# A change to a kernel

A Trainium2 kernel in raw Bass. Each change is traced through the code before it is run; then its result is given, and at the end why.

## The inputs

From the reference program:

~~~python
D_MODEL = 1024
BATCH = 1
SEQ = 1024
DEPTH = 1
CHUNK = 64
Q_BLOCK = 128
EPS = 1e-6
DA_HEADS = 4
DA_HEAD_DIM = 64
DA_V_DIM = 2 * DA_HEAD_DIM
DA_WIDTH = DA_HEADS * DA_V_DIM
ALIBI_MAX = 8.0
RET_HEADS = 4
RET_QK_DIM = 64
RET_V_DIM = 128
RET_WIDTH = RET_HEADS * RET_V_DIM
MIX_WIDTH = DA_WIDTH + RET_WIDTH
DA_Q_COLS = DA_HEADS * 2 * DA_HEAD_DIM
DA_K_COLS = DA_HEADS * 2 * DA_HEAD_DIM
DA_V_COLS = DA_WIDTH
RET_Q_COLS = RET_HEADS * RET_QK_DIM
RET_K_COLS = RET_HEADS * RET_QK_DIM
RET_V_COLS = RET_WIDTH
RET_G_COLS = RET_WIDTH
IN_COLS = DA_Q_COLS + DA_K_COLS + DA_V_COLS + RET_Q_COLS + RET_K_COLS + RET_V_COLS + RET_G_COLS
MOE_GROUPS = 4
MOE_EXPERTS_PER_GROUP = 8
MOE_EXPERTS = MOE_GROUPS * MOE_EXPERTS_PER_GROUP
MOE_TOP_K = 2
MOE_HIDDEN = 512
MOE_BLOCK = 128
N_MIXERS = 4
D_FF = 4 * D_MODEL
RMS_EPS = 1e-6
CONV_KERNEL = 31
SHORT_CONV = 3
FOX_HEADS = 16
FOX_HEAD_DIM = D_MODEL // FOX_HEADS
GLA_HEADS = 4
GLA_DK = D_MODEL // 2
GLA_DV = D_MODEL
def setup_inputs(seed=0):
    out = dict(first_inputs(seed))
    for name, value in second_inputs(seed + 1).items():
        if name != "x":
            out[name + "_2"] = value
    return out
def setup_inputs(seed=0):
    import zlib
    import numpy as np
    out = dict(_drawn_inputs(seed))
    spreads = {}
    factors = {'da_lambda_q2': 8.0,
     'router_group_b': 4.538,
     'router_expert_b': 3.091,
     'a_b_in_2': 4.532,
     'a_ln_b_2': 5.151,
     'a_b_out_2': 3.086}
    for name, (base, spread) in spreads.items():
        noise = np.random.default_rng([zlib.crc32(name.encode()), seed]).standard_normal(out[name].shape)
        drawn = base * np.exp(spread * noise) if base else spread * noise
        out[name] = __import__('jax').numpy.asarray(drawn.astype(out[name].dtype))
    for name, factor in factors.items():
        out[name] = (out[name] * factor).astype(out[name].dtype)
    return out
~~~

## The kernel

This version passes the check below. Parts that the changes do not touch are left out, as marked.

~~~python
import math
from contextlib import ExitStack
import numpy as np
import concourse.bass as bass
from concourse import mybir
F32 = mybir.dt.float32
F16 = mybir.dt.float16
BF16 = mybir.dt.bfloat16
I32 = mybir.dt.int32
ALU = mybir.AluOpType
ACT = mybir.ActivationFunctionType
AX = mybir.AxisListType
P = 128
S = 1024
D = 1024
TT = S // P
KT = D // P
# ... lines 18 to 22 left out
NE = 32
# ... lines 24 to 29 left out
WS = 64.0
IWS = 1.0 / WS
UC = 512
UK = 4
SLOTS = 4
# ... lines 35 to 74 left out
    def __init__(self, engine, sem, base=0):
        self.engine, self.sem, self.n, self.base = engine, sem, 0, base
# ... lines 77 to 80 left out
def build(nc, a, out):
    with ExitStack() as ctx:
        def sb(name, cols, dt=F32, rows=P):
            return ctx.enter_context(nc.sbuf_tensor(name, [rows, cols], dt))
        def sem(name):
            return ctx.enter_context(nc.semaphore(name))
        H = sb("resid", TT * D)[:, :].rearrange("p (t d) -> p t d", t=TT)
        XTF = sb("xt", 2 * KT * S // 2)
        XH = XTF[:, 0:4096].bitcast(F16).rearrange("p (k t) -> p k t", k=KT)
        XL = XTF[:, 4096:8192].bitcast(F16).rearrange("p (k t) -> p k t", k=KT)
        stage = sb("stage", SLOTS * UK * UC)
        split = sb("split", SLOTS * 2 * UK * UC, F16)
        AR = sb("arena", 12288)
# ... lines 94 to 128 left out
        over_e = cols[0:1, 146:146 + NOVER + 1].bitcast(I32)
        n_over = cols[0:1, 162:163].bitcast(I32)
        rw = Z[:, 0:288]
        rwh = Z[:, 288:432].bitcast(F16)
        rwl = Z[:, 432:576].bitcast(F16)
        rb = Z[:, 576:612]
        gm = Z[:, 1280:2304]
        WORK = AR[:, 8192:12288]
        y = [AR[:, 8192 + 1024 * i:9216 + 1024 * i] for i in range(2)]
        hbuf = AR[:, 10240:10752]
        tbuf = AR[:, 10752:11264]
        sig = AR[:, 11264:11776]
        hTh = AR[:, 11776:12032].bitcast(F16).rearrange("p (k t) -> p k t", k=4)
        hTl = AR[:, 12032:12288].bitcast(F16).rearrange("p (k t) -> p k t", k=4)
        XG = [XTF[:, 1024 * i:1024 * i + 1024] for i in range(2)]
        xeh = [XTF[:, 2048 + 1024 * i:2560 + 1024 * i].bitcast(F16).rearrange("p (k t) -> p k t", k=KT)
               for i in range(2)]
# ... lines 146 to 151 stand in the diff
        cconv = Z[:, 0:288]
        cw = cconv[:, 0:248].rearrange("p (k j) -> p k j", k=KT)
        cb, lng, lnb, b_in = cconv[:, 248:256], cconv[:, 256:264], cconv[:, 264:272], cconv[:, 272:288]
        U = AR[:, 0:KT * (PAD + S)].rearrange("p (k t) -> p k t", k=KT)
        prod = [AR[:, 8448 + 512 * i:8960 + 512 * i] for i in range(4)]
        silu = [AR[:, 10496 + 512 * i:11008 + 512 * i] for i in range(3)]
        av = [junk[:, 512 * i:512 * i + 512] for i in range(2)]
        sv = [xn[:, 0, 512 * i:512 * i + 512] for i in range(2)]
        mean, rdev, var = xn[:, 0, :], xn[:, 1, :], junk[:, :]
        bo = gm
        HTh = AR[:, 0:2048].bitcast(F16).rearrange("p (k t) -> p k t", k=4)
        HTl = AR[:, 2048:4096].bitcast(F16).rearrange("p (k t) -> p k t", k=4)
        relu = [AR[:, 4096 + 512 * i:4608 + 512 * i] for i in range(2)]
        relu2 = [AR[:, 5120 + 512 * i:5632 + 512 * i] for i in range(2)]
        xn_rows = nc.dram_tensor("xn_rows", (S, D), F32, kind="Internal").ap()
        y_rows = nc.dram_tensor("y_rows", ((BLK_MAX + 1) * P, D), F32, kind="Internal").ap()
        x2_rows = nc.dram_tensor("x2_rows", (TT, P, D), F32, kind="Internal").ap()
        PS = ctx.enter_context(nc.psum_tensor("ps", [P, 4, 512], F32))
        PT = ctx.enter_context(nc.psum_tensor("pt", [P, 4, 512], F32))
        def tpair(par):
            return PT[:, 2 * par:2 * par + 2, :].rearrange("p b (k c) -> p (b k) c", k=4)
        def wstage(s):
            return stage[:, s * 2048:(s + 1) * 2048] if s < SLOTS else AR[:, (s - 4) * 2048:(s - 3) * 2048]
        def whi(s):
            if s < SLOTS:
                return split[:, s * 4096:s * 4096 + 2048]
            return AR[:, 4096 + (s - 4) * 2048:4096 + (s - 4) * 2048 + 1024].bitcast(F16)
        def wlo(s):
            if s < SLOTS:
                return split[:, s * 4096 + 2048:(s + 1) * 4096]
            return AR[:, 4096 + (s - 4) * 2048 + 1024:4096 + (s - 3) * 2048].bitcast(F16)
        QR = AR[:, 0:2048].rearrange("p (t s) -> p t s", t=2)
        KR = AR[:, 2048:4096].rearrange("p (t s) -> p t s", t=2)
        VR = AR[:, 4096:8192].rearrange("p (t v) -> p t v", t=TT)
        SG = AR[:, 8192:12288].rearrange("p (t v) -> p t v", t=TT)
        Qh, Ql, Kh, Kl = [AR[:, 2048 * i:2048 * i + 2048].bitcast(F16).rearrange("p (h s) -> p h s", h=NH)
                          for i in range(4)]
        V = AR[:, 8192:12288].rearrange("p (t v) -> p t v", t=TT)
        s_const = sem("const_loaded")
        s_misc = sem("tables_loaded")
# ... lines 192 to 197 stand in the diff
        s_free = [sem(f"bank_free{i}") for i in range(4)]
        s_std = sem("norm_std")
        s_xn = sem("norm_xn")
        s_tr = sem("norm_transposed")
        s_xh = sem("xt_hi")
        s_xl = sem("xt_lo")
        s_dve = sem("dve_step")
        s_act = sem("act_step")
        s_sig = sem("gate_sigmoid")
        s_rsc = sem("ret_scores")
        s_rm = sem("ret_masked")
        s_rst = sem("ret_state")
        s_ro = sem("ret_out")
        s_rss = sem("ret_std")
        s_rmix = sem("ret_mix")
        s_lam = sem("lambda")
# ... lines 214 to 231 left out
        s_rd = sem("router_diff")
        s_slots = sem("slots_known")
        s_gx = [sem(f"x_gathered{i}") for i in range(2)]
        s_zero = sem("zero_tile")
        s_cleared = sem("overflow_rows_cleared")
        s_sc = sem("unit_scaled")
        s_seen = sem("wait_seen")
        s_ix = sem("index_column")
        s_xt = sem("x_transposed")
        s_xeh = sem("x_hi")
        s_xel = sem("x_lo")
        s_g = sem("gate_done")
        s_u = sem("up_done")
        s_es = sem("expert_sigmoid")
        s_t = sem("gate_silu")
        s_h = sem("hidden")
# ... lines 248 to 253 stand in the diff
        s_yg = [sem(f"y_gathered{i}") for i in range(4)]
        s_cmb = sem("combined")
        s_x2 = sem("second_input")
        s_x2s = sem("second_input_stored")
        s_ox = sem("over_rows_gathered")
        s_oix = sem("over_index_column")
        s_ow = sem("over_unit_landed")
        s_ou = sem("over_unit_used")
        s_ot = sem("over_transposed")
        s_oc = sem("over_copied")
        s_os = sem("over_sigmoid")
        s_og = sem("over_silu")
        s_oh = sem("over_hidden")
        s_oy = sem("over_output")
        s_oys = sem("over_stored")
        s_tab = sem("conv_tables_loaded")
# ... lines 270 to 293 left out
        def load_unit(eng, n):
            s, r = n % SLOTS, n // SLOTS
            if r:
                eng.wait_ge(s_wh[s], r)
                eng.wait_ge(s_wo[s], r)
            eng.dma_start(wstage(s), a["w_dense_a"][n]).then_inc(s_wl[s], 16)
        def split_hi(act, n):
# ... lines 301 to 305 left out
            nc.scalar.activation(whi(s), wstage(s), ACT.Copy, scale=WS).then_inc(s_wh[s], 1)
        def split_lo(dve, n):
            s, r = n % SLOTS, n // SLOTS
            dve.wait_ge(s_wh[s], r + 1)
            nc.vector.scalar_tensor_tensor(out=wlo(s), in0=wstage(s), scalar=WS, in1=whi(s),
                                           op0=ALU.mult, op1=ALU.subtract).then_inc(s_wo[s], 1)
        def product(pe, out_ap, lh, ll, rh, rl, start, stop):
            nc.tensor.matmul(out_ap, lh, rh, start=start, stop=False)
            nc.tensor.matmul(out_ap, lh, rl, start=False, stop=False)
            return nc.tensor.matmul(out_ap, ll, rh, start=False, stop=stop)
        def last_group(n):
            return 8 * (n // 2) + 7 if n < 12 else 62 + (n - 12) // 2
        def group(pe, g, units, feature_major, ft, tk):
            if g >= 4:
                pe.wait_ge(s_free[g % 4], g // 4)
            for ui, n in enumerate(units):
                s, r = n % SLOTS, n // SLOTS
                pe.wait_ge(s_wo[s], r + 1)
                for kk in range(UK):
                    k = ui * UK + kk
                    if feature_major:
                        c = slice(kk * UC + ft * P, kk * UC + ft * P + P)
                        t = slice(tk * 512, tk * 512 + 512)
                        i = product(pe, PS[:, g % 4, :], whi(s)[:, c], wlo(s)[:, c], XH[:, k, t], XL[:, k, t],
                                    k == 0, k == KT - 1)
                    else:
                        c = slice(kk * UC, kk * UC + UC)
                        t = slice(tk * P, tk * P + P)
                        i = product(pe, PS[:, g % 4, :], XH[:, k, t], XL[:, k, t], whi(s)[:, c], wlo(s)[:, c],
# ... lines 335 to 351 left out
        def transposes(pe, r, t, src):
# ... lines 353 to 356 left out
            for k in range(KT):
                i = nc.tensor.transpose(tpair(t % 2)[:, k, :], src(t, k), ident)
            i.then_inc(s_tr, 1)
        def xt_hi(act, r, t):
            act.wait_ge(s_tr, TT * r + t + 1)
            nc.scalar.activation(XH[:, :, t * P:(t + 1) * P], tpair(t % 2), ACT.Copy).then_inc(s_xh, 1)
# ... lines 363 to 373 left out
        def chunk_dest(c, ft, tk):
            tok = slice(tk * 512, tk * 512 + 512)
            return [lambda: (QR if ft < 2 else KR)[:, ft % 2, tok], lambda: VR[:, tk, :], lambda: SG[:, tk, :],
                    lambda: (Qh[:, ft, tok], Ql[:, ft, tok]), lambda: (Kh[:, ft, tok], Kl[:, ft, tok]), lambda: V[:, tk, :]][c]()
        CHUNK_SCALE = [IWS, IWS, IWS, IWS * DH ** -0.5, IWS, IWS]
        BLOCKS = [(h, i) for h in range(NH) for i in range(TT)]
        NB = len(BLOCKS)
        def aT(par):
            return XTF[:, 4096 + par * 1024:4096 + (par + 1) * 1024].rearrange("p (k q) -> p k q", k=KT)
        def PB(par, m):
            return XTF[:, (2 * par + m) * 1024:(2 * par + m + 1) * 1024]
        def SC(m):
            return PS[:, 2 * m:2 * m + 2, :].rearrange("p b c -> p (b c)")
        sT = [xn[:, 0, 0:512], xn[:, 0, 512:1024]]
        qd = [xn[:, 1, 0:512], xn[:, 1, 512:1024]]
        ktok = [junk[:, 256:512], junk[:, 512:768]]
        state = junk[:, 0:256]
# ... lines 391 to 409 stand in the diff
            nc.vector.scalar_tensor_tensor(out=wlo(s), in0=wstage(s), scalar=WS, in1=whi(s),
                                           op0=ALU.mult, op1=ALU.subtract).then_inc(s_wo[s], 1)
        def expert_product(pe, bank, s0, e, lh, ll, done, between=None):
            for i in range(2):
                s = s0 + i
                if i and between:
                    between()
                pe.wait_ge(s_wo[s], BASE[s] + 1 + e)
                for kk in range(UK):
                    k, c = i * UK + kk, slice(kk * UC, kk * UC + UC)
                    m = product(pe, bank, lh[:, k, :], ll[:, k, :], whi(s)[:, c], wlo(s)[:, c], k == 0, k == KT - 1)
            m.then_inc(done, 1)
        def overflow(eng, body):
            eng.wait_ge(s_slots, 1)
            n = eng.value_load(n_over, min_val=0, max_val=NOVER)
            with eng.If(n > 0):
# ... lines 426 to 428 left out
        RB = BASE[0] + NE
        def load_b(sp, m):
            s, r = m % SLOTS, RB + m // SLOTS
            sp.wait_ge(s_wh[s], r)
            sp.wait_ge(s_wo[s], r)
# ... lines 434 to 436 left out
        def hi_b(act, m):
# ... lines 438 to 442 left out
            nc.scalar.activation(whi(s), wstage(s), ACT.Copy, scale=WS).then_inc(s_wh[s], 1)
        def lo_b(dve, m):
            s, r = m % SLOTS, RB + m // SLOTS
            dve.wait_ge(s_wh[s], r + 1)
            nc.vector.scalar_tensor_tensor(out=wlo(s), in0=wstage(s), scalar=WS, in1=whi(s),
                                           op0=ALU.mult, op1=ALU.subtract).then_inc(s_wo[s], 1)
        def group_b(pe, g, units, feature_major, ft, tk, before=None):
            pe.wait_ge(s_free[g % 4], g // 4)
            for ui, m in enumerate(units):
                s, r = m % SLOTS, RB + m // SLOTS
                pe.wait_ge(s_wo[s], r + 1)
                for kk in range(UK):
                    k = ui * UK + kk
                    if before:
                        before(k)
                    if feature_major:
                        c = slice(kk * UC + ft * P, kk * UC + ft * P + P)
                        t = slice(tk * 512, tk * 512 + 512)
                        i = product(pe, PS[:, g % 4, :], whi(s)[:, c], wlo(s)[:, c], XH[:, k, t], XL[:, k, t],
                                    k == 0, k == KT - 1)
                    else:
                        c = slice(kk * UC, kk * UC + UC)
                        t = slice(tk * P, tk * P + P)
                        i = product(pe, PS[:, g % 4, :], XH[:, k, t], XL[:, k, t], whi(s)[:, c], wlo(s)[:, c],
# ... lines 467 to 470 left out
        NC = DFF // UC
# ... lines 472 to 484 left out
        def mlp_hi(act, s, c):
            act.wait_ge(s_wl[s], 16 * (RM + 1) + 16 * c)
            if isinstance(c, int) and c == 0:
                g = 110 + s // 2
                act.wait_ge(s_full[g % 4], g // 4 + 1)
            nc.scalar.activation(whi(s), wstage(s), ACT.Copy, scale=WS).then_inc(s_wh[s], 1)
        def mlp_lo(dve, s, c):
            dve.wait_ge(s_wh[s], RM + 1 + c)
            nc.vector.scalar_tensor_tensor(out=wlo(s), in0=wstage(s), scalar=WS, in1=whi(s),
                                           op0=ALU.mult, op1=ALU.subtract).then_inc(s_wo[s], 1)
# ... lines 495 to 597 left out
        def router(dve, ch):
# ... lines 599 to 603 left out
            ch.done(V_.scalar_tensor_tensor(
                out=rL, in0=PS[:, 0, 0:TT * 36].rearrange("p (t c) -> p t c", t=TT), scalar=IWS,
# ... lines 606 to 686 left out
        def _(sp):
# ... lines 688 to 696 left out
            sp.dma_start(halfw[:, :], a["c_half"]).then_inc(s_const, 16)
            sp.dma_start(ret, a["c_ret"]).then_inc(s_const, 16)
            sp.dma_start(pos, a["c_pos"]).then_inc(s_const, 16)
            sp.dma_start(subg, a["subln_g"].to_broadcast([P, DV])).then_inc(s_const, 16)
            for j in range(4):
                sp.dma_start(lam_in[:, j * DH:(j + 1) * DH], a["lambdas"][j:j + 1, :].to_broadcast([P, DH]))\
                    .then_inc(s_const, 16)
            for n in range(4, DENSE_A):
                load_unit(sp, n)
            for t in range(TT):
                sp.wait_ge(s_tr, TT + t + 1)
                sp.dma_start(H[:, t, :], a["x"][t]).then_inc(s_x[t], 16)
            sp.dma_start(rw, a["router_w"]).then_inc(s_router_w, 16)
            sp.dma_start(rb, a["router_b"].to_broadcast([P, NG + NE])).then_inc(s_router_w, 16)
            sp.dma_start(gb[:, :], a["gains"][1:2, :].to_broadcast([P, D])).then_inc(s_gain, 16)
            expert_load(sp, "gate", 0)
# ... lines 713 to 729 stand in the diff
                        .then_inc(s_ow, 16)
                    sp.wait_ge(s_ou, 6 * j + u + 1)
                sp.sem_inc(s_seen, 1)
            overflow(sp, over)
            sp.wait_ge(s_tr, 3 * TT)
            sp.wait_ge(s_xn, 3 * TT)
            sp.dma_start(gb[:, :], a["gains"][2:3, :].to_broadcast([P, D])).then_inc(s_gain, 16)
            sp.dma_start(gm, a["gains"][3:4, :].to_broadcast([P, D])).then_inc(s_gain, 16)
            for m in range(SLOTS):
                load_b(sp, m)
            sp.dma_start(cconv, a["conv_tables"]).then_inc(s_tab, 16)
            for t in range(TT):
                sp.wait_ge(s_x2, t + 1)
                sp.dma_start(x2_rows[t], H[:, t, :]).then_inc(s_x2s, 16)
            for m in range(SLOTS, 12):
                load_b(sp, m)
# ... lines 746 to 754 left out
            def body(c, last):
                for s in range(SLOTS):
                    sp.wait_ge(s_wh[s], RM + c)
                    sp.wait_ge(s_wo[s], RM + c)
                    src = a["w_mlp"][bass.ds(SLOTS * c + s, 1), :, :].rearrange("o p c -> (o p) c")
                    sp.dma_start(wstage(s), src).then_inc(s_wl[s], 16)
# ... lines 761 to 768 left out
        def _(pool):
            zero = AR[:, 11264:12288]
# ... lines 771 to 774 left out
            for i in range(2):
                n = 14 + i
                pool.wait_ge(s_wh[n % SLOTS], n // SLOTS + 1)
                nc.gpsimd.tensor_scalar(wstage(n % SLOTS), wstage(n % SLOTS), WS, None, ALU.mult).then_inc(s_sc, 1)
                pool.wait_ge(s_sc, i + 1)
                nc.gpsimd.tensor_tensor(wlo(n % SLOTS), wstage(n % SLOTS), whi(n % SLOTS), ALU.subtract)\
                    .then_inc(s_wo[n % SLOTS], 1)
# ... lines 782 to 788 left out
            def gather(e, q):
                nc.gpsimd.tensor_copy(idx[q], tok_of[:, bass.ds(e, 1)]).then_inc(s_ix, 1)
                pool.wait_ge(s_ix, e + 1)
                pool.sem_inc(s_seen, 1)
                pool.indirect_dma_start(out=XG[q], out_offset=None, in_=xn_rows,
                                        in_offset=bass.IndirectOffsetOnAxis(ap=idx[q], axis=0))\
                    .then_inc(s_gx[q], 16)
            def store(e, q):
                pool.wait_ge(s_y[0], e + 1)
                pool.wait_ge(s_y[1], e + 1)
                dst = y_rows[bass.ds(e * P, P), :]
# ... lines 800 to 805 left out
            def body(e, q, first, last):
# ... lines 807 to 809 left out
                if not (first and q == 0):
# ... lines 811 to 816 left out
            def over(j):
                nc.gpsimd.tensor_copy(idx[0], tok_of[:, bass.ds(j + NE, 1)]).then_inc(s_oix, 1)
                pool.wait_ge(s_oix, j + 1)
                pool.sem_inc(s_seen, 1)
                pool.indirect_dma_start(out=XO, out_offset=None, in_=xn_rows,
                                        in_offset=bass.IndirectOffsetOnAxis(ap=idx[0], axis=0)).then_inc(s_ox, 16)
                pool.wait_ge(s_oy, j + 1)
                pool.dma_start(y_rows[bass.ds((j + NE) * P, P), :], y[0]).then_inc(s_oys, 16)
# ... lines 825 to 827 left out
            for t in range(TT):
                if t >= 4:
                    pool.wait_ge(s_cmb, 2 * (t - 3))
                for k in range(2):
                    pool.indirect_dma_start(out=YG[t % 4][k], out_offset=None, in_=y_rows,
                                            in_offset=bass.IndirectOffsetOnAxis(ap=slot[:, k, t:t + 1], axis=0))\
# ... lines 834 to 845 left out
            hs = slice(512, 1024)
# ... lines 847 to 854 left out
        def _(act):
# ... lines 856 to 865 left out
            def chunk(c):
                for g, ft, tk in chunk_groups(c):
                    if c == 2:
# ... lines 869 to 871 left out
                        nc.scalar.activation(xn[:, 0, (tk % 2) * 512:(tk % 2) * 512 + 512], PS[:, g % 4, :],
                                             ACT.Sigmoid, scale=IWS).then_inc(s_sig, 1)
                    elif c in (3, 4):
                        act.wait_ge(s_full[g % 4], g // 4 + 1)
                        nc.scalar.activation(chunk_dest(c, ft, tk)[0], PS[:, g % 4, :], ACT.Copy,
                                             scale=CHUNK_SCALE[c]).then_inc(s_qk, 1)
                    elif g % 2 == 0:
                        act.wait_ge(s_full[g % 4], g // 4 + 1)
                        nc.scalar.activation(chunk_dest(c, ft, tk), PS[:, g % 4, :], ACT.Copy,
# ... lines 881 to 889 left out
            for n in range(TT):
# ... lines 891 to 893 left out
                for h in range(NH):
                    i = nc.scalar.activation(gb[:, h * DV:(h + 1) * DV],
                                             PT[:, 2 + n % 2, h * DV:(h + 1) * DV], ACT.Square,
# ... lines 897 to 903 left out
            def t_evac(b):
# ... lines 905 to 909 left out
                nc.scalar.activation(aT(par)[:, 0:n, :], tpair(0)[:, 0:n, :], ACT.Copy).then_inc(s_aea, 1)
            def o_evac(b):
                h, i = BLOCKS[b]
                act.wait_ge(s_ao, b + 1)
                nc.scalar.activation(H[:, i, h * DV:(h + 1) * DV], PT[:, 2 + b % 2, 0:DV], ACT.Copy,
                                     scale=rows_rec[:, 2 * b:2 * b + 1])
                nc.scalar.activation(gb[:, b % 8 * DV:b % 8 * DV + DV], PT[:, 2 + b % 2, 0:DV],
# ... lines 917 to 935 left out
                xt_hi(act, 1, t)
            for t in range(TT + 2):
                if t < TT:
                    g = 49 + 2 * t
                    act.wait_ge(s_free[g % 4], g // 4 + 1)
                    act.wait_ge(s_free[(g - 1) % 4], (g - 1) // 4 + 1)
                    norm_stats(act, ch, t)
                if t >= 2:
                    xt_hi(act, 2, t - 2)
            for g in range(60, 64):
                act.wait_ge(s_full[g % 4], 16)
            for i in range(2):
                expert_hi(act, 2 + i, 0)
            act.wait_ge(s_rd, 1)
            nc.scalar.activation(rex, rex, ACT.Exp).then_inc(s_rx, 1)
            for i in range(2):
# ... lines 952 to 959 stand in the diff
            for q in range(2):
                xe_hi(q, q)
            for i in range(2):
                expert_hi(act, 2 + i, 1)
            def body(e, q, first, last):
                act.wait_ge(s_g, e + 1)
                if not (first and q == 0):
                    act.wait_ge(s_t, e)
                nc.scalar.activation(sig, PS[:, q, :], ACT.Sigmoid, scale=IWS).then_inc(s_es, 1)
                if not (last and q):
                    for s in (0, 1):
                        expert_hi(act, s, e + 1)
# ... lines 972 to 977 stand in the diff
                        expert_hi(act, s, e + 2)
                act.wait_ge(s_d[0], e + 1)
                if not (first):
# ... lines 981 to 988 stand in the diff
                nc.scalar.activation(XOT.rearrange("p (k t) -> p k t", k=KT), tpair(0), ACT.Copy).then_inc(s_oc, 1)
                act.wait_ge(s_ou, 6 * j + 2)
                nc.scalar.activation(sO, PS[:, 0, :], ACT.Sigmoid).then_inc(s_os, 1)
                act.wait_ge(s_ot, 2 * j + 2)
                nc.scalar.activation(hOT, PS[:, 3, :], ACT.Copy).then_inc(s_oc, 1)
                act.wait_ge(s_ou, 6 * j + 6)
                act.wait_ge(s_ys[0], 16 * NE // 2)
                nc.scalar.activation(y[0], PT[:, 2:4, :].rearrange("p b c -> p (b c)"), ACT.Copy).then_inc(s_oy, 1)
                act.wait_ge(s_oys, 16 * j + 16)
                act.sem_inc(s_seen, 1)
            overflow(act, over)
            for m in range(SLOTS):
                if m == 0:
                    act.wait_ge(s_u, NE)
                    act.wait_ge(s_g, NE)
                hi_b(act, m)
# ... lines 1005 to 1015 left out
            def gated(g):
# ... lines 1017 to 1022 left out
                nc.scalar.activation(dst[p % 2], PS[:, g % 4, :], fn, bias=b_in[:, 8 * i + k:8 * i + k + 1],
                                     scale=IWS).then_inc(s_free[g % 4], 1)
# ... lines 1025 to 1065 left out
            def silus(th, products_between):
                act.wait_ge(s_va, th + 1)
                hs = slice(th * 512, th * 512 + 512)
                nc.scalar.activation(rdev[:, hs], var[:, hs], ACT.Sqrt, bias=eps, scale=1.0).then_inc(s_rd2, 1)
                products(products_between)
                for k in range(KT + 1):
# ... lines 1072 to 1078 left out
                    if k:
                        act.wait_ge(s_si, q)
                        nc.scalar.activation(XH[:, k - 1, hs], silu[(q - 1) % 3], ACT.Copy).then_inc(s_ch, 1)
# ... lines 1082 to 1102 left out
            def body(c, last):
                for j in range(9):
                    if j < 8:
# ... lines 1106 to 1108 left out
                        nc.scalar.activation(relu[j % 2], PS[:, j % 4, :], ACT.Relu, scale=IWS)\
# ... lines 1110 to 1125 left out
        def _(dve):
# ... lines 1127 to 1146 left out
            def chunk(c):
                for g, ft, tk in chunk_groups(c):
                    if c == 2:
                        dve.wait_ge(s_sig, tk + 1)
                        nc.vector.scalar_tensor_tensor(
                            out=chunk_dest(c, ft, tk), in0=PS[:, g % 4, :], scalar=IWS,
# ... lines 1153 to 1172 left out
            def masked(n):
                par, blk = n % 2, slice(n * P, (n + 1) * P)
# ... lines 1175 to 1179 left out
                nc.vector.tensor_tensor(ktok[par], PT[:, par, 0:256], kdec, ALU.mult)
# ... lines 1181 to 1185 left out
            def update(n):
                dve.wait_ge(s_ro, n + 1)
                if n == 0:
                    nc.vector.tensor_copy(state, PT[:, n % 2, 256:512]).then_inc(s_rst, 1)
                else:
                    ch.done(nc.vector.tensor_tensor(state, state, cdec, ALU.mult))
                    nc.vector.tensor_tensor(state, PT[:, n % 2, 256:512], state, ALU.add).then_inc(s_rst, 1)
            def mix(n):
                dve.wait_ge(s_rss, n + 1)
                ch.done(nc.vector.reciprocal(rst4, std4))
                for h in range(NH):
                    hs = slice(h * DV, (h + 1) * DV)
                    i = nc.vector.scalar_tensor_tensor(
                        out=H[:, n, 512 + h * DV:512 + (h + 1) * DV], in0=PT[:, 2 + n % 2, hs],
# ... lines 1200 to 1238 left out
            for t in range(TT + 1):
                if t < TT:
                    xn_wait(dve, 1, t)
                    for h in range(NH):
                        hs = slice(h * DV, (h + 1) * DV)
# ... lines 1244 to 1254 left out
            for t in range(TT + 2):
                if t < TT:
                    dve.wait_ge(s_x[t], 32)
                    for c in range(2):
                        g = 48 + 2 * t + c
                        dve.wait_ge(s_full[g % 4], g // 4 + 1)
                        nc.vector.scalar_tensor_tensor(out=H[:, t, c * 512:c * 512 + 512], in0=PS[:, g % 4, :],
                                                       scalar=IWS, in1=H[:, t, c * 512:c * 512 + 512],
                                                       op0=ALU.mult, op1=ALU.add).then_inc(s_free[g % 4], 1)
                if 1 <= t <= TT:
                    if t >= 3:
                        dve.wait_ge(s_xs[(t - 1) % 2], 16 * ((t - 1) // 2))
                    norm_scale(dve, ch, 2, t - 1, TT + 1 + t)
                if t >= 2:
                    xt_lo(dve, 2, t - 2)
            for i in range(2):
                expert_lo(dve, 2 + i, 0)
            router(dve, ch)
            for i in range(2):
                expert_lo(dve, i, 0)
            def xe_lo(e, q):
                dve.wait_ge(s_xeh, e + 1)
# ... lines 1277 to 1284 stand in the diff
                dve.wait_ge(s_es, e + 1)
                nc.vector.scalar_tensor_tensor(out=tbuf, in0=PS[:, q, :], scalar=IWS, in1=sig,
                                               op0=ALU.mult, op1=ALU.mult).then_inc(s_t, 1)
                dve.wait_ge(s_u, e + 1)
                dve.wait_ge(s_t, e + 1)
                if not (first and q == 0):
                    dve.wait_ge(s_ht, e)
                nc.vector.scalar_tensor_tensor(out=hbuf, in0=PS[:, 2, :], scalar=IWS, in1=tbuf,
                                               op0=ALU.mult, op1=ALU.mult).then_inc(s_h, 1)
                if not (last and q):
                    expert_lo(dve, 0, e + 1)
                dve.wait_ge(s_hh, e + 1)
                nc.vector.tensor_tensor(hTl, PS[:, 3, :].rearrange("p (k t) -> p k t", k=4), hTh, ALU.subtract)\
                    .then_inc(s_hl, 1)
                if not (last and q):
                    expert_lo(dve, 1, e + 1)
                if not last:
                    xe_lo(e + 2, q)
                    for s in (2, 3):
                        expert_lo(dve, s, e + 2)
# ... lines 1305 to 1314 stand in the diff
                nc.vector.tensor_tensor(sO, PS[:, 0, :], sO, ALU.mult).then_inc(s_og, 1)
                dve.wait_ge(s_og, j + 1)
                dve.wait_ge(s_ou, 6 * j + 4)
                nc.vector.tensor_tensor(hO, PS[:, 1, :], sO, ALU.mult).then_inc(s_oh, 1)
            overflow(dve, over)
            for m in range(SLOTS):
                lo_b(dve, m)
            dve.wait_ge(s_gain, 64)
            for t in range(TT + 3):
                if t < TT:
                    dve.wait_ge(s_yg[t % 4], 32 * (t // 4 + 1))
                    for k in range(2):
                        nc.vector.scalar_tensor_tensor(out=H[:, t, :], in0=YG[t % 4][k], scalar=wk[:, k, t:t + 1],
                                                       in1=H[:, t, :], op0=ALU.mult, op1=ALU.add).then_inc(s_cmb, 1)
                        dve.wait_ge(s_cmb, 2 * t + k + 1)
                if 1 <= t <= TT:
                    u = t - 1
# ... lines 1332 to 1382 left out
            def out_tile(t, part):
# ... lines 1384 to 1387 left out
                g, c = 96 + 2 * t + part, slice(part * 512, part * 512 + 512)
                dve.wait_ge(s_full[g % 4], g // 4 + 1)
                nc.vector.scalar_tensor_tensor(out=H[:, t, c], in0=PS[:, g % 4, :], scalar=IWS, in1=H[:, t, c],
                                               op0=ALU.mult, op1=ALU.add).then_inc(s_free[g % 4], 1)
            def layer_norm(th):
                hs = slice(th * 512, th * 512 + 512)
                dve.wait_ge(s_st, KT * (th + 1))
                ch.done(nc.vector.tensor_scalar(mean[:, hs], PT[:, 2 * th, :], 1.0 / D, None, ALU.mult))
                ch.done(nc.vector.tensor_tensor(var[:, hs], mean[:, hs], mean[:, hs], ALU.mult))
                nc.vector.scalar_tensor_tensor(out=var[:, hs], in0=PT[:, 2 * th + 1, :], scalar=1.0 / D,
# ... lines 1398 to 1445 left out
            def body(c, last):
# ... lines 1447 to 1460 left out
                for j in range(8, 24):
                    t, n = (j - 8) // 2, j % 2
                    hs = slice(n * 512, n * 512 + 512)
                    dve.wait_ge(s_full[j % 4], G_MLP + 6 * c + j // 4 + 1)
                    nc.vector.scalar_tensor_tensor(out=H[:, t, hs], in0=PS[:, j % 4, :], scalar=IWS, in1=H[:, t, hs],
# ... lines 1466 to 1471 left out
        def _(pe):
# ... lines 1473 to 1490 left out
            def scores(n):
                par, blk = n % 2, slice(n * P, (n + 1) * P)
# ... lines 1493 to 1495 left out
                for h in range(NH):
                    t, r = h // 2, slice(DH * (h % 2), DH * (h % 2) + DH)
                    nc.tensor.matmul(PS[:, 2 * par + h % 2, t * P:(t + 1) * P], KR[r, t, blk], QR[r, t, blk],
                                     start=True, stop=True)
                for t in range(2):
                    i = nc.tensor.transpose(PT[:, par, t * P:(t + 1) * P], KR[:, t, blk], ident)
                i.then_inc(s_rsc, 1)
            def outputs(n):
# ... lines 1504 to 1507 left out
                for h in range(NH):
                    t, r0 = h // 2, DH * (h % 2)
                    nc.tensor.matmul(PT[r0:r0 + DH, par, 256 + t * DV:256 + (t + 1) * DV], ktok[par][:, h * DH:(h + 1) * DH],
# ... lines 1511 to 1513 left out
                for h in range(NH):
                    t, j = h // 2, 2 * (h % 2) + h // 2
                    o = PT[:, 2 + par, h * DV:(h + 1) * DV]
# ... lines 1517 to 1535 left out
            def att_scores(b):
                h, i = BLOCKS[b]
                W = P * (i + 1)
                qs = slice(i * P, (i + 1) * P)
                for m in range(2):
                    r = slice(m * DH, (m + 1) * DH)
                    if b:
                        pe.wait_ge(s_ae, 2 * (b - 1) + m + 1)
                    for c0 in range(0, W, 512):
# ... lines 1545 to 1547 left out
                        ks = slice(c0, c0 + n)
# ... lines 1549 to 1567 left out
            def att_out(b):
# ... lines 1569 to 1573 left out
                for k in range(i + 1):
                    j = nc.tensor.matmul(PT[:, 2 + b % 2, 0:DV], aT(b % 2)[:, k, :], V[:, k, h * DV:(h + 1) * DV],
# ... lines 1576 to 1602 left out
            for t in range(TT):
                for k in range(KT):
                    tk, c = slice(t * P, (t + 1) * P), slice(k * 36, k * 36 + 36)
                    i = product(pe, PS[:, 0, t * 36:(t + 1) * 36], XH[:, k, tk], XL[:, k, tk], rwh[:, c], rwl[:, c],
# ... lines 1607 to 1622 left out
            for n in range(2 * TT):
                i = nc.tensor.matmul(PS[:, 0, 0:BLK_MAX + 1], rA[:, n, :], rB[:, n, :],
                                     start=n == 0, stop=n == 2 * TT - 1)
            i.then_inc(s_rp, 1)
            def x_transposes(e, q):
                pe.wait_ge(s_gx[q], 16 * (e // 2 + 1) if isinstance(e, int) else 8 * (e - q) + 16)
                if not (isinstance(e, int) and e == 0):
                    pe.wait_ge(s_xel, e)
                for k in range(KT):
                    i = nc.tensor.transpose(tpair(0)[:, k, :], XG[q][:, k * P:(k + 1) * P], ident)
                i.then_inc(s_xt, 1)
            pe.wait_ge(s_slots, 1)
            for q in range(2):
                x_transposes(q, q)
            pe.wait_ge(s_xel, 1)
            expert_product(pe, PS[:, 0, :], 2, 0, xeh[0], xel[0], s_g)
            def h_transposes(e, very_first):
# ... lines 1640 to 1645 stand in the diff
            def body(e, q, first, last):
                if not (first and q == 0):
                    pe.wait_ge(s_h, e)
                expert_product(pe, PS[:, 2, :], 0, e, xeh[q], xel[q], s_u)
                if not (last and q):
                    if not (first and q == 0):
                        pe.wait_ge(s_t, e)
                    pe.wait_ge(s_xel, e + 2)
                    expert_product(pe, PS[:, 1 - q, :], 2, e + 1, xeh[1 - q], xel[1 - q], s_g,
                                   between=lambda: h_transposes(e, first and q == 0))
                else:
                    h_transposes(e, False)
# ... lines 1658 to 1676 stand in the diff
                    i = nc.tensor.transpose(tpair(0)[:, k, :], XO[:, k * P:(k + 1) * P], ident)
                i.then_inc(s_ot, 1)
                pe.wait_ge(s_oc, 2 * j + 1)
                for u in range(6):
                    pe.wait_ge(s_ow, 96 * j + 16 * u + 16)
                    if u == 4:
                        pe.wait_ge(s_oh, j + 1)
                        for k in range(4):
                            i = nc.tensor.transpose(PS[:, 3, k * P:(k + 1) * P], hO[:, k * P:(k + 1) * P], ident)
                        i.then_inc(s_ot, 1)
                        pe.wait_ge(s_oc, 2 * j + 2)
                    for kk in range(UK):
                        c = slice(kk * UC, kk * UC + UC)
                        if u < 4:
                            k = u % 2 * UK + kk
                            i = nc.tensor.matmul(PS[:, u // 2, :], XOT[:, k * P:(k + 1) * P], wO[:, c],
                                                 start=k == 0, stop=k == KT - 1)
                        else:
                            i = nc.tensor.matmul(PT[:, u - 2, :], hOT[:, kk * P:(kk + 1) * P], wO[:, c],
                                                 start=kk == 0, stop=kk == UK - 1)
# ... lines 1697 to 1701 left out
            for c in (s_h, s_t, s_hl):
# ... lines 1703 to 1711 left out
            def sums(th):
                for n, k in enumerate(SUM_ORDER[th]):
                    conv_wait(pe, (k, th))
                    nc.tensor.matmul(PT[:, 2 * th, :], ones, HC(k, th), start=n == 0, stop=n == KT - 1)
                    pe.wait_ge(s_sq, KT * th + n + 1)
                    nc.tensor.matmul(PT[:, 2 * th + 1, :], ones, squared[n % 2], start=n == 0, stop=n == KT - 1)\
                        .then_inc(s_st, 1)
            def out_groups(t):
                half_ = t // (TT // 2)
                for c in range(2):
                    first = lambda k: pe.wait_ge(s_cl, KT * half_ + k + 1)
                    group_b(pe, 96 + 2 * t + c, (8 + 2 * c, 9 + 2 * c), False, 0, t,
                            before=first if t % (TT // 2) == 0 and c == 0 else None)
# ... lines 1725 to 1733 left out
            def body(c, last):
                for j in range(8):
# ... lines 1736 to 1739 left out
                    for s in range(2):
                        pe.wait_ge(s_wo[s], RM + 1 + c)
                        for kk in range(UK):
                            k = s * UK + kk
                            cs = slice(kk * UC + ft * P, kk * UC + ft * P + P)
                            ts = slice(th * 512, th * 512 + 512)
                            i = product(pe, PS[:, j % 4, :], whi(s)[:, cs], wlo(s)[:, cs], XH[:, k, ts], XL[:, k, ts],
                                        k == 0, k == KT - 1)
                    i.then_inc(s_full[j % 4], 1)
                for j in range(8, 24):
# ... lines 1750 to 1752 left out
                    pe.wait_ge(s_wo[s], RM + 1 + c)
                    pe.wait_ge(s_ml, 8 * c + (4 if t < 4 else 8))
                    ts = slice(t * P, (t + 1) * P)
                    for k in range(UK):
                        cs = slice(k * UC, k * UC + UC)
                        i = product(pe, PS[:, j % 4, :], HTh[:, k, ts], HTl[:, k, ts], whi(s)[:, cs], wlo(s)[:, cs],
                                    k == 0, k == UK - 1)
                    i.then_inc(s_full[j % 4], 1)
            mlp_chunks(pe, body)
def unit_layout(w):
    k, n = w.shape
    u = w.reshape(k // (UK * P), UK, P, n // UC, UC).transpose(3, 0, 2, 1, 4)
    return u.reshape(-1, P, UK * UC)
# ... lines 1766 to 1769 left out
def kernel(**inputs):
# ... lines 1771 to 1776 left out
    NCH = DFF // UC
    w_a = np.concatenate([w_in[2 * c:2 * c + 2] for c in order] + [unit_layout(f["w_out"][0])])
    arrays = {
# ... lines 1780 to 1793 left out
        "w_mlp": np.concatenate([unit_layout(f["mlp_w1_2"][0]).reshape(NCH, 2, P, UK * UC),
                                 unit_layout(f["mlp_w2_2"][0]).reshape(2, NCH, P, UK * UC).transpose(1, 0, 2, 3)],
                                axis=1).reshape(-1, P, UK * UC),
# ... lines 1797 to 1803 left out
    for name, value in arrays.items():
        value = np.ascontiguousarray(value)
        sent["in_" + name] = value
        aps[name] = nc.dram_tensor("in_" + name, value.shape, mybir.dt.from_np(value.dtype),
                                   kind="ExternalInput").ap()
    out = nc.dram_tensor("out_0", (S, D), F32, kind="ExternalOutput").ap()
# ... lines 1810 to 1812 left out
~~~

## The check

Each version is built for the chip and then run in the instruction-level simulator with its race detector on. The run must end, and the outputs must be finite and agree with the reference within bounds. A version can fail by a data race, a semaphore race, a deadlock, NaN or inf, wrong values, a read of memory that it has not written, or a refusal by the build. The simulator fills memory that was never written with NaN and refuses most reads of bytes that still belong to an earlier tile.

## Change 1, to the kernel above

~~~diff
--- before.py
+++ after.py
@@ -146,6 +146,7 @@
         xel = [XTF[:, 2560 + 1024 * i:3072 + 1024 * i].bitcast(F16).rearrange("p (k t) -> p k t", k=KT)
                for i in range(2)]
         YG = [[AR[:, 2048 * i + 1024 * k:2048 * i + 1024 * k + 1024] for k in range(2)] for i in range(4)]
+        hTf = XTF[:, 7680:8192].rearrange("p (k t) -> p k t", k=4)
         XO, XOT = XTF[:, 4096:5120], XTF[:, 5120:6144]
         hO, hOT, sO = XTF[:, 6144:6656], XTF[:, 6656:7168], XTF[:, 7168:7680]
         wO = AR[:, 0:2048]
@@ -192,6 +193,7 @@
         s_gain = sem("gain_loaded")
         s_x = [sem(f"x_loaded{i}") for i in range(TT)]
         s_wl = [sem(f"w_landed{i}") for i in range(6)]
+        s_wn = [sem(f"w_native{i}") for i in range(2)]
         s_wh = [sem(f"w_hi{i}") for i in range(6)]
         s_wo = [sem(f"w_lo{i}") for i in range(6)]
         s_full = [sem(f"bank_full{i}") for i in range(4)]
@@ -248,6 +250,7 @@
         s_ht = sem("hidden_transposed")
         s_hh = sem("hidden_hi")
         s_hl = sem("hidden_lo")
+        s_hf = sem("hidden_full")
         s_d = [sem(f"down_done{i}") for i in range(2)]
         s_y = [sem(f"y_half{i}") for i in range(2)]
         s_ys = [sem(f"y_stored{i}") for i in range(2)]
@@ -391,19 +394,26 @@
         lam_in = AR[:, 10240:10496]
         lam_dot = AR[:, 10496:10624].rearrange("p (j d) -> p j d", j=2)
         BASE = [4, 4, 4, 4, 0, 0]
-        def expert_load(sp, kind, e):
+        def native(q):
+            return AR[:, 2048:4096] if q == 0 else AR[:, 6144:8192]
+        def expert_load(sp, kind, e, q=None):
             s0 = {"up": 0, "gate": 2, "down": 4}[kind]
             for i in range(2):
                 s = s0 + i
+                src = a["w_" + kind][bass.ds(2 * e + i, 1), :, :].rearrange("o p c -> (o p) c")
+                if s == 5:
+                    if not (isinstance(e, int) and e < 2):
+                        sp.wait_ge(s_d[1], e - 1)
+                    sp.dma_start(native(q), src).then_inc(s_wn[q], 16)
+                    continue
                 if not (isinstance(e, int) and BASE[s] + e == 0):
                     sp.wait_ge(s_wh[s], BASE[s] + e)
                     sp.wait_ge(s_wo[s], BASE[s] + e)
-                src = a["w_" + kind][bass.ds(2 * e + i, 1), :, :].rearrange("o p c -> (o p) c")
                 sp.dma_start(wstage(s), src).then_inc(s_wl[s], 16)
         def expert_hi(act, s, e):
             act.wait_ge(s_wl[s], 16 * (BASE[s] + 1) + 16 * e)
             if not (isinstance(e, int) and e == 0):
-                act.wait_ge([s_u, s_u, s_g, s_g, s_d[0], s_d[1]][s], e)
+                act.wait_ge([s_u, s_u, s_g, s_g, s_d[0]][s], e)
             nc.scalar.activation(whi(s), wstage(s), ACT.Copy, scale=WS).then_inc(s_wh[s], 1)
         def expert_lo(dve, s, e):
             dve.wait_ge(s_wh[s], BASE[s] + 1 + e)
@@ -713,17 +723,16 @@
             def body(e, q, first, last):
                 expert_load(sp, "up", e)
                 if first and q == 0:
-                    expert_load(sp, "down", e)
+                    expert_load(sp, "down", e, q)
                 if not (last and q):
                     expert_load(sp, "gate", e + 1)
                 if not (first and q == 0):
-                    expert_load(sp, "down", e)
+                    expert_load(sp, "down", e, q)
             pairs(body, sp)
             def over(j):
                 e = sp.value_load(over_e[:, bass.ds(j, 1)], min_val=0, max_val=NE - 1)
-                for i in range(2):
-                    sp.wait_ge(s_wh[4 + i], NE)
-                    sp.wait_ge(s_wo[4 + i], NE)
+                sp.wait_ge(s_wh[4], NE)
+                sp.wait_ge(s_wo[4], NE)
                 for u in range(6):
                     w = a[("w_gate", "w_up", "w_down")[u // 2]]
                     sp.dma_start(wO, w[bass.ds(2 * e + u % 2, 1), :, :].rearrange("o p c -> (o p) c"))\
@@ -952,8 +961,7 @@
                 expert_hi(act, i, 0)
             act.wait_ge(s_rd, 2)
             nc.scalar.activation(rde, rde, ACT.Exp).then_inc(s_rx, 1)
-            for i in range(2):
-                expert_hi(act, 4 + i, 0)
+            expert_hi(act, 4, 0)
             def xe_hi(e, q):
                 act.wait_ge(s_xt, e + 1)
                 nc.scalar.activation(xeh[q], tpair(0), ACT.Copy).then_inc(s_xeh, 1)
@@ -972,6 +980,10 @@
                 act.wait_ge(s_ht, e + 1)
                 nc.scalar.activation(hTh, PS[:, 3, :].rearrange("p (k t) -> p k t", k=4), ACT.Copy)\
                     .then_inc(s_hh, 1)
+                if not (first and q == 0):
+                    act.wait_ge(s_d[1], e)
+                nc.scalar.activation(hTf, PS[:, 3, :].rearrange("p (k t) -> p k t", k=4), ACT.Copy)\
+                    .then_inc(s_hf, 1)
                 if not last:
                     xe_hi(e + 2, q)
                     for s in (2, 3):
@@ -981,8 +993,7 @@
                     act.wait_ge(s_ys[q], 8 * e if q == 0 else 8 * (e - 1))
                 nc.scalar.activation(y[q][:, 0:512], PT[:, 2, :], ACT.Copy, scale=IWS).then_inc(s_y[0], 1)
                 if not (last and q):
-                    for s in (4, 5):
-                        expert_hi(act, s, e + 1)
+                    expert_hi(act, 4, e + 1)
             pairs(body, act)
             def over(j):
                 act.wait_ge(s_ot, 2 * j + 1)
@@ -1277,8 +1288,7 @@
                 nc.vector.tensor_tensor(xel[q], tpair(0), xeh[q], ALU.subtract).then_inc(s_xel, 1)
             for q in range(2):
                 xe_lo(q, q)
-            for i in range(2):
-                expert_lo(dve, 4 + i, 0)
+            expert_lo(dve, 4, 0)
             for i in range(2):
                 expert_lo(dve, 2 + i, 1)
             def body(e, q, first, last):
@@ -1305,10 +1315,9 @@
                 dve.wait_ge(s_d[1], e + 1)
                 if not (first):
                     dve.wait_ge(s_ys[q], 8 * e if q == 0 else 8 * (e - 1))
-                nc.vector.tensor_scalar(y[q][:, 512:1024], PT[:, 3, :], IWS, None, ALU.mult).then_inc(s_y[1], 1)
+                nc.vector.tensor_copy(y[q][:, 512:1024], PT[:, 3, :]).then_inc(s_y[1], 1)
                 if not (last and q):
-                    for s in (4, 5):
-                        expert_lo(dve, s, e + 1)
+                    expert_lo(dve, 4, e + 1)
             pairs(body, dve)
             def over(j):
                 dve.wait_ge(s_os, j + 1)
@@ -1640,6 +1649,7 @@
                 pe.wait_ge(s_h, e + 1)
                 if not very_first:
                     pe.wait_ge(s_hl, e)
+                    pe.wait_ge(s_hf, e)
                 for k in range(4):
                     i = nc.tensor.transpose(PS[:, 3, k * P:(k + 1) * P], hbuf[:, k * P:(k + 1) * P], ident)
                 i.then_inc(s_ht, 1)
@@ -1658,19 +1668,25 @@
                 if not last:
                     x_transposes(e + 2, q)
                 pe.wait_ge(s_hl, e + 1)
-                for i in range(2):
-                    s = 4 + i
-                    pe.wait_ge(s_wo[s], BASE[s] + 1 + e)
-                    if not (first and q == 0):
-                        pe.wait_ge(s_y[i], e)
-                    for k in range(UK):
-                        c = slice(k * UC, k * UC + UC)
-                        m = product(pe, PT[:, 2 + i, :], hTh[:, k, :], hTl[:, k, :], whi(s)[:, c], wlo(s)[:, c],
-                                    k == 0, k == UK - 1)
-                    m.then_inc(s_d[i], 1)
+                pe.wait_ge(s_wo[4], BASE[4] + 1 + e)
+                if not (first and q == 0):
+                    pe.wait_ge(s_y[0], e)
+                for k in range(UK):
+                    c = slice(k * UC, k * UC + UC)
+                    m = product(pe, PT[:, 2, :], hTh[:, k, :], hTl[:, k, :], whi(4)[:, c], wlo(4)[:, c],
+                                k == 0, k == UK - 1)
+                m.then_inc(s_d[0], 1)
+                pe.wait_ge(s_hf, e + 1)
+                pe.wait_ge(s_wn[q], 16 if first else 8 * (e - q) + 16)
+                if not (first and q == 0):
+                    pe.wait_ge(s_y[1], e)
+                for k in range(UK):
+                    m = nc.tensor.matmul(PT[:, 3, :], hTf[:, k, :], native(q)[:, k * UC:k * UC + UC],
+                                         start=k == 0, stop=k == UK - 1)
+                m.then_inc(s_d[1], 1)
             pairs(body, pe)
             def over(j):
-                for c in (s_h, s_t, s_hl, s_xel, s_y[0], s_y[1]):
+                for c in (s_h, s_t, s_hl, s_hf, s_xel, s_y[0], s_y[1]):
                     pe.wait_ge(c, NE)
                 pe.wait_ge(s_ox, 16 * j + 16)
                 for k in range(KT):
~~~

### Trace

1. The diff, hunk by hunk.
 - `hTf`: a new fp32 view of XTF[:, 7680:8192].
 - `s_wn[0..1]` and `s_hf`: new semaphores.
 - `expert_load`: slot 5 no longer goes through `wstage(5)`. It goes to `native(q)`, which is AR[2048:4096] or AR[6144:8192], after `s_d[1] >= e - 1`.
 - `expert_hi`: the s_d[1] entry leaves the wait list.
 - SP `body` passes q; SP `over` drops its slot 5 waits.
 - ACT prologue: split of slot 5 removed. ACT body: a second read of PS bank 3 into `hTf`. ACT tail: only slot 4 is split.
 - DVE: slot 5 splits removed; y's second half becomes a plain copy of PT bank 3.
 - PE: `h_transposes` also waits for `s_hf`; the second down half is one fp32 matmul per k into PT bank 3; `over` also waits for `s_hf`.

2. Space of the native buffers. `wstage(4)` is AR[0:2048], `whi(4)` AR[4096:5120] and `wlo(4)` AR[5120:6144]. The old slot 5 held AR[2048:4096] and AR[6144:8192], exactly the two native buffers. Nothing grows in SBUF, and slot 4 does not overlap them.

3. Does the first load of native(1) overwrite live data? It is issued in SP body(1) with no s_d wait, since e = 1 is below 2. Before it, `expert_load(sp, "up", 1)` waits for s_wh[0] and s_wo[0] to reach 5. The fifth s_wo[0] comes from `expert_lo(dve, i, 0)`, after `router(dve, ch)`. Attention's `Kl` is long finished, and the old code wrote `whi(5)` here already after `s_rd` 2. native(0) takes its first load at the same place as the old `wstage(5)`. Closed.

4. Reuse of native(q). The load for e = 2 waits s_d[1] >= 1, the end of expert 0's second half. e = 3 waits 2, and e = 31 waits 30, the end of expert 29. Each is the last reader of that parity. The landing counts on PE are 16 for e = 0 and 1, then 8*(2-0)+16 = 32 for e = 2, 8*(3-1)+16 = 32 for e = 3, and 8*30+16 = 256 for e = 31. Each semaphore receives 16 loads of 16, so 256 agrees. Only one load per s_wn[q] is in flight, since the next waits for the PE that already waited for the previous one. No mixed partial counts arise.

5. Can SP, ACT and PE block each other? SP at down(e) needs expert e-2 finished. That expert needs up(e-2), gate(e-2), down(e-2), all issued earlier, and s_y[1] >= e-2, which DVE gives in body(e-3). ACT waits s_d[1] >= e before `hTf`; PE issues `h_transposes(e)` after expert e-1's down matmuls, so the count arrives before or with s_ht = e+1. PE's second half waits s_hf >= e+1, which ACT gives once that transposition is done. `h_transposes(e)` waits s_hf >= e, from the preceding body. The cycle does not form.

6. Placement of `hTf`. XG ends at 2048, xeh/xel end at 4096, XO and XOT take 4096:6144, and hO, hOT, sO take 6144:7680. 7680:8192 is free in this phase. It was XL[:, 7, :], read by the router products. Those precede the h transposes on PE, and matmuls complete in program order, so s_ht orders ACT's write after them. Later XL writes follow later PE transposes, hence all `hTf` reads. Closed.

7. Values. `hTf` copies the transposed `hbuf` unscaled, the native weights lack WS, and the product lacks WS, so `tensor_copy` without IWS is right. Both matmul operands are fp32 in SBUF, the output is one bank of 512 columns, start is set at k == 0. `over` uses fp32 matmuls of the same form.

8. PS bank 3 after the change. The lines on ACT are `nc.scalar.activation(hTh, PS[:, 3, :]...).then_inc(s_hh, 1)`, then `act.wait_ge(s_d[1], e)` (skipped for e = 0), then `nc.scalar.activation(hTf, PS[:, 3, :]...).then_inc(s_hf, 1)`. On DVE: `dve.wait_ge(s_hh, e + 1)`, then `nc.vector.tensor_tensor(hTl, PS[:, 3, :]..., hTh, ALU.subtract)`. Does anything order ACT's second read against DVE's read? For e = 0, s_hh becomes 1 when hTh is written. DVE may then start if its earlier `expert_lo(dve, 0, 1)` is done, and ACT goes straight to `hTf`. DVE never waits for s_hf, and ACT never waits for s_hl between the two activations.

9. Does another wait separate them? For e = 7, s_d[1] >= 7 was met before the transposes of expert 7, by step 5, so it gives no delay. `s_hf` is waited for only on PE, as is `s_hl` in the printed lines. Both reads cover all 128 partitions and all 512 columns of PS bank 3. The Trainium skill's PSUM page says that two different engines on one bank and quadrant at once raise PSUM_COLLISION, a ScalarE read with a VectorE read included, and that colliding readers mostly get wrong data. The two reads are therefore an unordered bank conflict. The only timing escape is DVE being delayed in `expert_lo(dve, 0, e + 1)`, and that is a chance of schedule; in the final expert (last and q) even that instruction is absent.

10. Was the bank ordered before? The old body had one ACT read, then s_hh, then the DVE read; PE's next write waited for s_hl. Other hi/lo pairs shown (`xeh`/`xel`, `sig`/`tbuf`) have ACT's read end before DVE's begins. The y evacuation uses PT bank 2 on ACT and bank 3 on DVE, two separate banks. So this is the one new shared-bank overlap. PE's overwrite is covered by both s_hl and s_hf.

11. Remaining places. YG overwrites both native regions; the gathers need stored y rows, whose stores wait `s_y[1]`, which follows s_d[1]. The exact Pool wait before the gathers is left out. SP `over` writes only AR[0:2048], covered by s_wh[4] and s_wo[4] at 32. Whether a left-out line still waits on s_wh[5] or s_wo[5] is not visible.

12. Weighing. Buffer reuse, counts, scaling and progress all close. What stays open is ACT's second read of PS bank 3 beside DVE's read of the same bank, first met in expert 0 and repeated for every expert, with the final one the most exposed. It is a read against a read, so a detector that counts only accesses with a write would let it through; under the bank rule it is a conflict. The forecast is a PSUM bank conflict reported as a race.

Verdict before the run: it fails with a data race (chance of passing: 35 in 100).

### Result

The version failed with a data race.

~~~text
PsumBankConflict: PSUM bank conflict (core 0): DVE READ(ps) and the earlier Activation READ(ps) both use PSUM bank 3, partitions 0-31, and nothing orders them: the earlier instruction is Activation instruction #326 and engine DVE is only synchronized with Activation instructions through #325.
Prior Instruction I-2075 : ACT Activation out=[dt.float32@xt_set+7680:[[8192, 128], [1, 512]]] in=[dt.float32@ps_set+1536:[[2048, 128], [1, 512]], 0, 1, 0] func=ActivationFunctionType.Copy  update:S[hidden_full]++1
Current Instruction I-4176 : DVE TensorTensor wait:S[hidden_hi]>=1 out=[dt.float16@arena_set+24064:[[24576, 128], [1, 512]]] in=[dt.float32@ps_set+1536:[[2048, 128], [1, 512]], dt.float16@arena_set+23552:[[24576, 128], [1, 512]]] op=AluOpType.subtract  update:S[hidden_lo]++1
~~~

## Trying a fix

Steps 8 and 9 found this fault. Activation #326 is the `hTf` copy (I-2075); DVE's subtract (I-4176) waits only `hidden_hi` >= 1, which #325 raised, so both read PS bank 3 unordered. DVE needs a wait on `hidden_full` as well.

~~~diff
--- before.py
+++ after.py
@@ -1305,4 +1305,5 @@
                     expert_lo(dve, 0, e + 1)
                 dve.wait_ge(s_hh, e + 1)
+                dve.wait_ge(s_hf, e + 1)
                 nc.vector.tensor_tensor(hTl, PS[:, 3, :].rearrange("p (k t) -> p k t", k=4), hTh, ALU.subtract)\
                     .then_inc(s_hl, 1)
~~~

DVE's subtract now starts after both ACT reads of bank 3 in every expert, the last included. The new wait needs `s_d[1]` >= e through ACT. PE issues that increment before the transposes of expert e, and DVE's share of it lies in earlier bodies, so no cycle forms. The counts stay one per expert. The remaining risk is a second fault that the first one hid, in a left-out wait on slot 5 or in the reused regions. Chance of passing: 86 in 100.

The patched version passed the check.

The run confirms the cure: every DVE read of bank 3 for `hTl` now follows both ScalarE reads, though the patched version was not run on a chip. The overlap given up is the one that the bank rule forbids. `act.wait_ge(s_hl, e + 1)` before the `hTf` copy would be another place to mend. The pass also covers the forecast's risk in left-out lines, as far as the check sees.

## Why change 1 failed

The rule is in the Trainium skill's PSUM page: ScalarE and VectorE on one bank and quadrant at once collide, two reads included. Before the change the `hTh` copy was ScalarE's one read of that bank per expert, and `s_hh` marked its end. By the page's measurement, a chip would raise the error and mostly return wrong data whenever the two reads overlap (not run).

The trace in hindsight. The forecast was right. Steps 8 and 9 decided it, and both hold: the first found the missing order, the second supplied the bank rule. The result settles the doubt in step 12, since the checker does report two reads of one bank, and it does so in expert 0 as forecast. Step 11 left two points to lines not printed: Pool's wait before the gathers, and any remaining waits on slot 5. The patched version passed, so neither fails the simulator's check in it.

To carry over. When a change adds a second PSUM read behind a first whose increment releases another engine, check that the new read and the other engine's access to that bank and quadrant are ordered, whichever comes first. Unordered reads by ScalarE and VectorE of one bank and quadrant conflict without any write.
